# A change to a kernel

A Trainium2 kernel in raw Bass. Each change is traced through the code before it is run; then its result is given, and at the end why.

## The inputs

From the reference program:

~~~python
D_MODEL = 1024
BATCH = 1
SEQ = 512
DEPTH = 1
DEC_BATCH = 1
DEC_SEQ = 256
PAST_LEN = 128
A_HEADS = 4
A_HD = 64
A_VD = 2 * A_HD
A_ROT = A_HD // 4
A_THETA = 500000.0
Q_BLOCK = 128
R_HEADS = 4
R_DK = 64
R_DV = 2 * R_DK
R_CHUNK = 128
R_THETA = 10000.0
N_GROUPS = 4
EXPERTS_PER_GROUP = 8
N_EXPERTS = N_GROUPS * EXPERTS_PER_GROUP
TOP_K = 2
D_EXPERT = 512
EXPERT_BLOCK = 256
EPS = 1e-6
A_QK_W = A_HEADS * 2 * A_HD
A_V_W = A_HEADS * A_VD
R_QK_W = R_HEADS * R_DK
R_V_W = R_HEADS * R_DV
IN_WIDTHS = (A_QK_W, A_QK_W, A_V_W, R_QK_W, R_QK_W, R_V_W, R_V_W, D_MODEL, D_MODEL)
D_IN = sum(IN_WIDTHS)
kernel_name = 'hybrid_diffattn_retention_hmoe'
_drawn_inputs = setup_inputs
def setup_inputs(seed: int = 0) -> dict:
    key = jax.random.key(seed)
    ks = jax.random.split(key, 24)
    f32 = jnp.float32
    def nrm(k, shape, scale):
        return jax.random.normal(k, shape, f32) * scale
    base_decay = jnp.log(-jnp.log1p(-(2.0 ** (-5.0 - jnp.arange(R_HEADS, dtype=f32)))))
    return {
        'x_prompt': nrm(ks[0], (BATCH, SEQ, D_MODEL), 1.0),
        'x_sample': nrm(ks[1], (DEC_BATCH, DEC_SEQ, D_MODEL), 1.0),
        'attn_norm_g': 1.0 + nrm(ks[2], (DEPTH, D_MODEL), 0.02),
        'w_in': nrm(ks[3], (DEPTH, D_MODEL, D_IN), D_MODEL ** -0.5),
        'lam_q1': nrm(ks[4], (DEPTH, A_HD), 0.1),
        'lam_k1': nrm(ks[5], (DEPTH, A_HD), 0.1),
        'lam_q2': nrm(ks[6], (DEPTH, A_HD), 0.1),
        'lam_k2': nrm(ks[7], (DEPTH, A_HD), 0.1),
        'subln_g': 1.0 + nrm(ks[8], (DEPTH, A_VD), 0.02),
        'ret_decay_f': base_decay[None, :] + nrm(ks[9], (DEPTH, R_HEADS), 0.05),
        'ret_decay_b': base_decay[None, :] + nrm(ks[10], (DEPTH, R_HEADS), 0.05),
        'w_pa': nrm(ks[11], (DEPTH, A_V_W, D_MODEL), A_V_W ** -0.5),
        'w_pb': nrm(ks[12], (DEPTH, R_V_W, D_MODEL), R_V_W ** -0.5),
        'w_out': nrm(ks[13], (DEPTH, D_MODEL, D_MODEL), D_MODEL ** -0.5),
        'ffn_norm_g': 1.0 + nrm(ks[14], (DEPTH, D_MODEL), 0.02),
        'w_rg': nrm(ks[15], (DEPTH, D_MODEL, N_GROUPS), D_MODEL ** -0.5),
        'b_rg': nrm(ks[16], (DEPTH, N_GROUPS), 0.01),
        'w_re': nrm(ks[17], (DEPTH, N_GROUPS, D_MODEL, EXPERTS_PER_GROUP), D_MODEL ** -0.5),
        'b_re': nrm(ks[18], (DEPTH, N_GROUPS, EXPERTS_PER_GROUP), 0.01),
        'w1': nrm(ks[19], (DEPTH, N_EXPERTS, D_MODEL, D_EXPERT), D_MODEL ** -0.5),
        'w3': nrm(ks[20], (DEPTH, N_EXPERTS, D_MODEL, D_EXPERT), D_MODEL ** -0.5),
        'w2': nrm(ks[21], (DEPTH, N_EXPERTS, D_EXPERT, D_MODEL), D_EXPERT ** -0.5),
        'final_norm_g': 1.0 + nrm(ks[22], (D_MODEL,), 0.02),
    }
def setup_inputs(seed=0):
    import zlib
    import numpy as np
    out = dict(_drawn_inputs(seed))
    spreads = {}
    factors = {'subln_g': 2.948,
     'b_rg': 15.713,
     'b_re': 7.74,
     'final_norm_g': 22.544,
     'ffn_norm_g': 2.703}
    for name, (base, spread) in spreads.items():
        noise = np.random.default_rng([zlib.crc32(name.encode()), seed]).standard_normal(out[name].shape)
        drawn = base * np.exp(spread * noise) if base else spread * noise
        out[name] = jnp.asarray(drawn.astype(out[name].dtype))
    for name, factor in factors.items():
        out[name] = (out[name] * factor).astype(out[name].dtype)
    return out
~~~

## The kernel

This version passes the check below. Parts that the changes do not touch are left out, as marked.

~~~python
from contextlib import ExitStack
import concourse.bass as bass
from concourse import mybir
F32 = mybir.dt.float32
F32R = mybir.dt.float32r
I32 = mybir.dt.int32
U32 = mybir.dt.uint32
ALU = mybir.AluOpType
ACT = mybir.ActivationFunctionType
AX = mybir.AxisListType
P = 128
D = 1024
KC = D // P
SEQS = (512, 256)
T = sum(SEQS)
NT = T // P
H = 4
HD = 64
VD = 128
D_IN = 5120
NCH = D_IN // 512
C_Q, C_V, C_R, C_VR, C_GR, C_GA, C_GB = 0, 1024, 1536, 2048, 2560, 3072, 4096
NG, EPG = 4, 8
NE = NG * EPG
FF = 512
CAP = 128
# ... lines 27 to 32 stand in the diff
RELW = 7 * P
PIECE = 2048
RAWS = 6
HLS = 4
ZP = 2 * NCH
PP = 8
PRE = ZP + PP
# ... lines 40 to 73 left out
def hybrid_layer(nc, A):
    ctx = ExitStack()
    base = (nc.sbuf_base + 63) // 64 * 64
    RAW_O, HL_O, D_O, E_O = 0, 48 * KB, 112 * KB, 160 * KB
    def at(name, off, shape, dt=F32):
        return nc.alloc_sbuf_tensor_at(name, shape, dt, offset=base + off)
    raw = [at(f"raw{s}", RAW_O + s * 8 * KB, [P, PIECE]) for s in range(RAWS)]
    whi = [at(f"whi{s}", HL_O + s * 8 * KB, [P, PIECE], F32R) for s in range(HLS)]
    wlo = [at(f"wlo{s}", HL_O + (HLS + s) * 8 * KB, [P, PIECE], F32R) for s in range(HLS)]
    xTh = at("xTh", D_O, [P, KC, T], F32R)
    xTl = at("xTl", D_O + 24 * KB, [P, KC, T], F32R)
    oTh = [at(f"oTh{b}", D_O + b * 12 * KB, [P, H, T], F32R) for b in range(2)]
    oTl = [at(f"oTl{b}", D_O + (2 + b) * 12 * KB, [P, H, T], F32R) for b in range(2)]
# ... lines 87 to 93 left out
    def small(name, shape, dt=F32):
        n = 4
        for s in shape[1:]:
            n *= s
        t = at(name, off[0], shape, dt)
        off[0] += (n + 31) // 32 * 32
        return t
    gn1 = small("gn1", [P, KC])
# ... lines 102 to 105 left out
    lamv = small("lamv", [P, 4])
# ... lines 107 to 109 left out
    sume = small("sume", [P, 2, 2])
    rc = small("rc", [P, 2, 2])
    gates = small("gates", [P, 2, NT])
    slotf = small("slotf", [P, 2, NT])
    sloti = small("sloti", [P, 2, NT], U32)
    idxt = small("idxt", [P, NB + 1], I32)
# ... lines 116 to 121 stand in the diff
    FREE = 212800 - F_O
    assert FREE >= 36 * KB + 2400, FREE
    xin = at("xin", F_O, [P, NT, D])
# ... lines 125 to 131 stand in the diff
    zqk = [at("zqk0", F_O, [P, 4, 1024]), at("zqk1", RAW_O, [P, 2, 1024])]
    zr = [at("zr0", F_O + 16 * KB, [P, 4, 512]), at("zr1", RAW_O + 8 * KB, [P, 2, 512])]
    zv = [at("zv0", HL_O + 24 * KB, [P, 4, 512]), at("zv1", RAW_O + 12 * KB, [P, 2, 512])]
    zvr = [at("zvr0", HL_O + 32 * KB, [P, 4, 512]), at("zvr1", RAW_O + 16 * KB, [P, 2, 512])]
    zgr = [at("zgr0", HL_O + 40 * KB, [P, 4, 512]), at("zgr1", RAW_O + 20 * KB, [P, 2, 512])]
    silu = [at("silu0", HL_O + 48 * KB, [P, 4, 512]), at("silu1", HL_O + 56 * KB, [P, 2, 512])]
# ... lines 138 to 141 left out
    prob = [at(f"prob{s}", F_O + s * 4 * KB, [P, 2, 512]) for s in range(2)]
    att = [at(f"att{s}", F_O + 8 * KB + s * 2 * KB, [P, 512]) for s in range(2)]
    attT = [at(f"attT{s}", F_O + 12 * KB + s * 2 * KB, [P, 512]) for s in range(2)]
    smk = [at(f"smk{s}", F_O + 16 * KB + s * 2 * KB, [P, 512]) for s in range(2)]
    oun = at("oun", F_O + 20 * KB, [P, 4, 512])
    yun = at("yun", F_O + 28 * KB, [P, 4, 512])
    mg = at("mg", F_O, [P, NT, D])
    gat = [at(f"gat{s}", F_O + (24 + 4 * s) * KB, [P, 2, 512]) for s in range(2)]
    prd = [at(f"prd{s}", F_O + 32 * KB + s * 2 * KB, [P, 512]) for s in range(2)]
# ... lines 151 to 171 left out
    XT_O = D_O
# ... lines 173 to 178 left out
    xg = at("xg", XT_O + 40 * KB, [P, D])
    ystage = at("ystage", XT_O + 44 * KB, [P, D])
    ehi = whi + [at(f"whi{s}", F_O + s % 4 * 8 * KB, [P, PIECE], F32R) for s in (4, 5)]
    elo = wlo + [at(f"wlo{s}", F_O + (2 + s % 4) * 8 * KB, [P, PIECE], F32R) for s in (4, 5)]
# ... lines 183 to 186 left out
    ps = [ctx.enter_context(nc.psum_tensor(f"ps{i}", [P, 512], F32)) for i in range(8)]
# ... lines 188 to 191 left out
    z_d = nc.dram_tensor("z_scratch", [T, D_IN], F32, kind="Internal").ap()
    xn_d = nc.dram_tensor("xn_scratch", [T, D], F32, kind="Internal").ap()
    y_d = nc.dram_tensor("y_scratch", [NB * CAP, D], F32, kind="Internal").ap()
    def sem(name):
        return ctx.enter_context(nc.semaphore(name))
    with ctx:
        s_cst = sem("s_cst")
# ... lines 199 to 201 left out
        s_raw = [sem(f"s_raw{s}") for s in range(RAWS)]
        s_hi = sem("s_hi")
        s_lo = sem("s_lo")
# ... lines 205 to 210 left out
        s_nth = sem("s_nth")
        s_ntc = sem("s_ntc")
        s_ntl = sem("s_ntl")
# ... lines 214 to 217 left out
        s_zlv = [sem(f"s_zlv{s}") for s in range(2)]
# ... lines 219 to 223 left out
        s_rotv = sem("s_rotv")
        s_rotp = sem("s_rotp")
# ... lines 226 to 233 stand in the diff
        s_qT = sem("s_qT")
        s_qTc = sem("s_qTc")
# ... lines 236 to 238 left out
        s_a = sem("s_a")
# ... lines 240 to 242 left out
        s_oc = sem("s_oc")
# ... lines 244 to 251 left out
        s_gl = [sem(f"s_gl{s}") for s in range(2)]
        s_gs = sem("s_gs")
        s_pm = sem("s_pm")
        s_mgd = sem("s_mgd")
# ... lines 256 to 263 left out
        s_rr = sem("s_rr")
        s_rst = [sem(f"s_rst{s}") for s in range(2)]
# ... lines 266 to 278 left out
        s_gx = sem("s_gx")
# ... lines 280 to 284 left out
        s_sgm = sem("s_sgm")
# ... lines 286 to 291 left out
        s_ys = sem("s_ys")
        s_md = sem("s_md")
        s_yz = sem("s_yz")
        s_zr = sem("s_zr")
# ... lines 296 to 307 left out
        w_out = A["w_out"][0].rearrange("(p c) n -> p c n", c=KC)
        w_pab = [A[n][0].rearrange("(h p) n -> p h n", p=P) for n in ("w_pa", "w_pb")]
# ... lines 310 to 315 stand in the diff
        def rotary(eng, link, v, half, cs, sn, tmp):
            groups = v.shape[1]
            x1, x2_ = v[:, :, 0:half], v[:, :, half:2 * half]
            cb, sb = (a.unsqueeze(1).to_broadcast([P, groups, half]) for a in (cs, sn))
            r = [tmp[:, k, :].rearrange("p (g d) -> p g d", d=half) for k in range(4)]
# ... lines 321 to 327 left out
        def _(sp):
            for t in range(2):
                sp.dma_start(xin[:, t, :], x_tiles[t]).then_inc(s_x[t], 16)
            sp.dma_start(cst[:, :], A["consts"]).then_inc(s_cst, 16)
            sp.dma_start(gn1[:, :], A["attn_norm_g"][0].rearrange("(p c) -> p c", c=KC)).then_inc(s_par, 16)
# ... lines 333 to 345 left out
            def z_pieces(i):
                for j in range(4):
                    sp.wait_ge(s_lo, 4 * i + (j - 3))
# ... lines 349 to 351 left out
            def z_rows(s, dst, c0, n, done):
                t0, nt = SEQ_T0[s], SEQ_NT[s]
                rows = z_d[t0 * P:(t0 + nt) * P, :].rearrange("(t p) n -> p t n", p=P)
                sp.dma_start(dst[s][:, :, :], rows[:, :, c0:c0 + n]).then_inc(done[s], 16)
# ... lines 356 to 364 left out
            sp.wait_ge(s_lo, ZP)
# ... lines 366 to 370 left out
            def p_piece(p):
                slot = (3 + p) % RAWS
                dst = raw[slot][:, :].rearrange("p (c n) -> p c n", n=512)
# ... lines 374 to 378 left out
                sp.dma_start(dst, src).then_inc(s_raw[slot], 16)
# ... lines 380 to 384 left out
            sp.wait_ge(s_o, 24)
# ... lines 386 to 408 stand in the diff
                sp.dma_start(wrt[:, :, NG + g * EPG:NG + (g + 1) * EPG],
# ... lines 410 to 413 left out
            for t in range(NT):
                if t == 0:
                    sp.wait_ge(s_mgd, 2 * NT)
# ... lines 417 to 419 left out
            def e_pieces(b, e):
                for j in range(6):
                    sp.wait_ge(s_lo, 6 * b + (PRE - 5 + j))
                    src = e_w[("w1", "w3", "w2")[j // 2]][bass.ds(e, 1), :, (j % 2) * PIECE:(j % 2 + 1) * PIECE]
                    sp.dma_start(raw[j][:, :], src[0]).then_inc(s_raw[j], 16)
            sp.wait_ge(s_lo, PRE)
# ... lines 426 to 440 left out
        def _(pe):
            def split_mm(out, ah, al, bh, bl, first, last):
# ... lines 443 to 450 stand in the diff
                    if n >= 4:
                        pe.wait_ge(s_ntc, n - 3)
                    for c in range(4):
# ... lines 454 to 463 stand in the diff
                        pe.wait_ge(s_zev, n - 3)
                    for j in range(2):
                        s = 2 * m + j
                        if t == 0:
                            pe.wait_ge(s_lo, 4 * i + (s + 1))
                        for k in range(4):
                            c = 4 * j + k
                            mm = split_mm(bank[:, :], xTh[:, c, t * P:(t + 1) * P], xTl[:, c, t * P:(t + 1) * P],
                                          whi[s][:, k * 512:(k + 1) * 512], wlo[s][:, k * 512:(k + 1) * 512],
                                          c == 0, c == KC - 1)
                        if t == NT - 1 and j == 0:
                            mm.then_inc(s_pe, 1)
                    mm.then_inc(s_zmm, 1)
# ... lines 477 to 481 left out
            def to_columns(s):
                for g in range(12):
# ... lines 484 to 488 left out
                    for t in range(SEQ_NT[s]):
                        src = zqk[s][:, t, g * P:(g + 1) * P] if g < 8 else zr[s][:, t, (g - 8) * P:(g - 7) * P]
                        mm = pe.transpose(ps[4 + 2 * (g % 2)][:, t * P:(t + 1) * P], src, ident)
                    mm.then_inc(s_qT, 1)
# ... lines 493 to 502 left out
            def attend(s, i0):
# ... lines 504 to 546 left out
                for n in range(i0, i1):
# ... lines 548 to 550 left out
                    if n == i0:
                        pe.wait_ge(s_zlv[s], 16 * 3)
# ... lines 553 to 555 left out
                    pe.wait_ge(s_a, n + 1)
                    if n >= 1:
                        pe.wait_ge(s_aTc, n)
                    for kt in range(nt):
                        mm = pe.transpose(ps[4][:, kt * P:(kt + 1) * P], att[n % 2][:, kt * P:(kt + 1) * P], ident)
                    mm.then_inc(s_aT, 1)
# ... lines 562 to 568 left out
            pe.wait_ge(s_oc, 16)
# ... lines 570 to 574 left out
            pe.wait_ge(s_oc, 24)
            pe.wait_ge(s_ryc, 8)
            outputs_to_columns(1, 0)
# ... lines 578 to 597 stand in the diff
                        pe.wait_ge(s_mTl, n - 1)
                    for c in range(4):
                        mm = pe.transpose(ps[4 + n % 2][:, c * P:(c + 1) * P], mg[:, t, 4 * j + c::KC], ident)
                    mm.then_inc(s_mT, 1)
            def route_columns(t):
# ... lines 603 to 605 left out
                for j in range(2):
                    for c in range(4):
                        mm = pe.transpose(ps[j][:, c * P:(c + 1) * P], rrow[t % 2][:, 4 * j + c::KC], ident)
                    mm.then_inc(s_rTm, 1)
            def logits(t):
# ... lines 611 to 615 left out
                for c in range(KC):
                    mm = pe.matmul(ps[2][:, 0:NG + NE], rT[:, c, :], wrt[:, c, :],
                                   start=(c == 0), stop=(c == KC - 1))
                mm.then_inc(s_lg, 1)
            merged_to_columns(0)
            for t in range(NT):
# ... lines 622 to 624 left out
                for n in range(2):
                    if t >= 1:
                        pe.wait_ge(s_x2, 2 * t + n - 1)
                    for j in range(2):
                        p = 2 * n + j
                        if t == 0:
                            pe.wait_ge(s_lo, ZP + 4 + p + 1)
# ... lines 632 to 664 left out
            def e_block(b, last):
# ... lines 666 to 686 left out
                for j in range(2):
                    q = 4 + j
                    pe.wait_ge(s_lo, 6 * b + (PRE + q + 1))
                    for n in range(2):
                        for k in range(2):
                            c = 2 * j + k
                            w = slice(k * D + n * 512, k * D + n * 512 + 512)
                            mm = split_mm(ps[6 + n][:, :], hTh[:, c, :], hTl[:, c, :],
                                          ehi[q][:, w], elo[q][:, w], c == 0, c == 3)
                    if j == 0:
                        mm.then_inc(s_pe, 1)
                mm.then_inc(s_y, 1)
# ... lines 699 to 706 left out
        def _(act):
            def hi_piece(slot_raw, use, slot, freed=None):
                act.wait_ge(s_raw[slot_raw], 16 * use)
                if freed is not None:
                    act.wait_ge(*freed)
                act.activation(ehi[slot][:, :], raw[slot_raw][:, :], ACT.Copy).then_inc(s_hi, 1)
            act.wait_ge(s_lame, 1)
            act.activation(lamv[:, 2:4], lamv[:, 0:2], ACT.Exp).then_inc(s_lame, 1)
            act.activation(decay[:, :], decay[:, :], ACT.Exp).then_inc(s_decay, 1)
            for t in range(0, NT, 2):
                act.wait_ge(s_x[t], 16)
# ... lines 718 to 728 stand in the diff
                               junk[:, (n % 2) * 512:(n % 2 + 1) * 512].rearrange("p (c k) -> p c k", k=P),
                               ACT.Copy).then_inc(s_nth, 1)
# ... lines 731 to 753 left out
            act.activation(wdec[:, :, :], wdec[:, :, :], ACT.Exp).then_inc(s_wexp, 1)
            z_step(NCH // 2 - 1, last=True)
            act.wait_ge(s_gsub, 1)
            def columns_out(s):
                S = SEQ_NT[s] * P
                for g in range(12):
# ... lines 760 to 762 left out
                    dst = qkT[:, g // 4, g % 4, 0:S] if g < 8 else rqkT[:, (g - 8) // 2, g % 2, 0:S]
                    act.activation(dst, ps[4 + 2 * (g % 2)][:, 0:S], ACT.Copy).then_inc(s_qTc, 1)
# ... lines 765 to 771 left out
            def attend(s, i0):
                nt = SEQ_NT[s]
                S = nt * P
                i1 = i0 + H * nt
                def exps(n):
                    act.wait_ge(s_mx, n + 1)
                    if n >= 2:
                        act.wait_ge(s_a, n - 1)
# ... lines 780 to 784 left out
                def squares(n):
                    _, h, qt = ITS[n]
                    act.wait_ge(s_oc, n + 1)
                    square(oun[:, qt, h * VD:(h + 1) * VD], 4 * qt + h)
                    if qt == nt - 1:
                        act.wait_ge(s_ryc, 4 * s + h + 1)
                        for t in range(nt):
                            square(yun[:, t, h * VD:(h + 1) * VD], 4 * nt + 4 * t + h)
                exps(i0)
# ... lines 794 to 802 stand in the diff
                    if n >= 2:
                        act.wait_ge(s_o, n - 1)
                    act.activation(attT[n % 2][:, 0:S], ps[4][:, 0:S], ACT.Copy).then_inc(s_aTc, 1)
# ... lines 806 to 815 left out
            def columns_hi(s, b):
                for h in range(H):
                    act.wait_ge(s_oT, 8 * s + 4 * b + h + 1)
                    cols = slice(SEQ_T0[s] * P, (SEQ_T0[s] + SEQ_NT[s]) * P)
                    act.activation(oTh[b][:, h, cols], ps[5 + 2 * (h % 2)][:, 0:SEQ_NT[s] * P], ACT.Copy,
                                   scale=gsub[:, 0:1] if b == 0 else 1.0).then_inc(s_oTh, 1)
# ... lines 822 to 829 left out
            for p in range(2):
# ... lines 831 to 833 left out
                hi_piece((3 + p) % RAWS, [6, 1][p], p)
            columns_hi(1, 0)
# ... lines 836 to 848 stand in the diff
                for j in range(2):
                    n = 2 * t + j
# ... lines 851 to 863 left out
            for t in range(NT):
# ... lines 865 to 869 left out
                if t >= 2:
                    act.wait_ge(s_rst[t % 2], 16 * (t // 2))
# ... lines 872 to 877 left out
            act.activation(gq[:, 1, :, :], gq[:, 0, :, :], ACT.Exp).then_inc(s_re, 1)
            act.activation(v6[:, 3, :], v6[:, 2, :], ACT.Exp).then_inc(s_re, 1)
# ... lines 880 to 890 left out
            def e_block(b, last):
# ... lines 892 to 896 left out
                act.activation(sg[:, :], ps[0][:, :], ACT.Sigmoid).then_inc(s_sgm, 1)
# ... lines 898 to 907 left out
                act.wait_ge(s_ys, 16 * b + 16)
                for n in range(2):
                    act.activation(ystage[:, n * 512:(n + 1) * 512], ps[6 + n][:, :], ACT.Copy).then_inc(s_yc, 1)
# ... lines 911 to 919 stand in the diff
                e_block(b, last=False)
# ... lines 921 to 927 left out
        def _(dve):
            n_link = [0]
            def link(ins):
                n_link[0] += 1
                ins.then_inc(s_dv, 1)
                dve.wait_ge(s_dv, n_link[0])
            def lo_piece(slot_raw, slot, q):
                dve.wait_ge(s_hi, q)
                dve.tensor_tensor(elo[slot][:, :], raw[slot_raw][:, :], ehi[slot][:, :].bitcast(F32),
                                  ALU.subtract).then_inc(s_lo, 1)
# ... lines 938 to 947 left out
            for k in range(2):
                link(dve.tensor_tensor_reduce(out=lamr[:, 2 * k, :], in0=lamr[:, 2 * k, :], in1=lamr[:, 2 * k + 1, :],
                                              scale=1.0, scalar=0.0, op0=ALU.mult, op1=ALU.add,
# ... lines 951 to 959 left out
            for t in range(1, NT, 2):
                dve.wait_ge(s_x[t], 16)
                link(dve.tensor_tensor_reduce(out=rt_sq[:, :], in0=xin[:, t, :], in1=xin[:, t, :], scale=1.0, scalar=0.0,
                                              op0=ALU.mult, op1=ALU.add, accum_out=ssq[:, t:t + 1]))
# ... lines 964 to 986 stand in the diff
                link(dve.tensor_tensor(wdec[:, h, :], wdec[:, h, :], junk[:, 0:RELW], ALU.add))
            dve.sem_inc(s_warg, 1)
            with dve.Fori(1, NCH // 2 - 1) as i:
                z_lo(i)
            z_lo(NCH // 2 - 1)
# ... lines 992 to 1000 left out
            def attend(s, i0):
                nt = SEQ_NT[s]
                S = nt * P
                i1 = i0 + H * nt
                def maxes(n):
                    b = 2 * (n % 2)
                    dve.wait_ge(s_sc, n + 1)
                    dve.tensor_reduce(mx[:, n % 2, 0:1], ps[b][:, 0:S], AX.X, ALU.max)
                    link(dve.tensor_reduce(mx[:, n % 2, 1:2], ps[b + 1][:, 0:S], AX.X, ALU.max))
                    dve.tensor_scalar(nm[:, n % 2, :], mx[:, n % 2, :], -HD ** -0.5, None,
                                      ALU.mult).then_inc(s_mx, 1)
                def weights(n):
# ... lines 1013 to 1024 stand in the diff
                    if n >= 2:
                        dve.wait_ge(s_ry, n - 1)
                    dve.scalar_tensor_tensor(out=smk[n % 2][:, 0:S], in0=ps[6][:, 0:S], scalar=HD ** -0.5,
                                             in1=wdec[:, h, (3 - kt) * P:(3 - kt) * P + S],
                                             op0=ALU.mult, op1=ALU.mult).then_inc(s_rm, 1)
# ... lines 1030 to 1037 stand in the diff
                                        ps[7][:, 0:S].rearrange("p (t v) -> p t v", v=VD)).then_inc(s_ryc, 1)
                maxes(i0)
                for n in range(i0, i1):
                    weights(n)
                    if n + 1 < i1:
                        maxes(n + 1)
# ... lines 1044 to 1052 stand in the diff
                w = 8 * nt
                dve.wait_ge(s_osq, w if s == 0 else 32 + w)
                rsqrt(0, w, VD, link)
                dve.sem_inc(s_rstd2, 1)
                dve.wait_ge(s_silu, s + 1)
                for h in range(H):
# ... lines 1059 to 1064 left out
            def columns_lo(s, b):
                for h in range(H):
# ... lines 1067 to 1069 left out
                    dve.scalar_tensor_tensor(out=oTl[b][:, h, cols], in0=ps[5 + 2 * (h % 2)][:, 0:SEQ_NT[s] * P],
                                             scalar=gsub[:, 0:1] if b == 0 else 1.0,
                                             in1=oTh[b][:, h, cols].bitcast(F32),
                                             op0=ALU.mult, op1=ALU.subtract).then_inc(s_oTl, 1)
# ... lines 1074 to 1082 left out
            for p in range(2):
                lo_piece((3 + p) % RAWS, p, ZP + p + 1)
            columns_lo(1, 0)
# ... lines 1086 to 1109 stand in the diff
                    n = 2 * t + j
                    dve.wait_ge(s_mTh, n + 1)
                    dve.tensor_tensor(mTl[t % 2][:, 4 * j:4 * j + 4, :].rearrange("p c k -> p (c k)"),
                                      ps[4 + n % 2][:, :],
                                      mTh[t % 2][:, 4 * j:4 * j + 4, :].rearrange("p c k -> p (c k)").bitcast(F32),
                                      ALU.subtract).then_inc(s_mTl, 1)
            def route_logits(t):
                dve.wait_ge(s_lg, t + 1)
                dve.tensor_tensor(lg[:, t, :], ps[2][:, 0:NG + NE], brt[:, :], ALU.add).then_inc(s_rx, 1)
            merged_lo(0)
            for t in range(NT):
# ... lines 1121 to 1123 left out
                for n in range(2):
                    dve.wait_ge(s_w, 2 * t + n + 1)
                    dve.tensor_tensor(x2[:, t, n * 512:(n + 1) * 512], ps[6 + n][:, :],
                                      xres[:, n * 512:(n + 1) * 512], ALU.add).then_inc(s_x2, 1)
# ... lines 1128 to 1162 left out
            link(dve.scalar_tensor_tensor(out=sel[:, :, :], in0=A1[:, :, :], scalar=-BIG, in1=sel[:, :, :],
                                          op0=ALU.mult, op1=ALU.add))
# ... lines 1165 to 1170 stand in the diff
            dve.wait_ge(s_rk, 1)
            cnt = ps[3][:, NT * NE:(NT + 1) * NE]
# ... lines 1173 to 1178 stand in the diff
            a, d = 0, 1
            while d < NE:
                link(dve.tensor_tensor(run[:, 1 - a, Z0:], run[:, a, Z0:], run[:, a, Z0 - d:Z0 + NE - d], ALU.add))
# ... lines 1182 to 1224 left out
            def x_lo(n):
                for j in range(2):
                    dve.wait_ge(s_eTh, n * 2 + (j + 1))
                    dve.tensor_tensor(eTl[:, 4 * j:4 * j + 4, :].rearrange("p c k -> p (c k)"), ps[2 + j][:, :],
                                      eTh[:, 4 * j:4 * j + 4, :].rearrange("p c k -> p (c k)").bitcast(F32),
                                      ALU.subtract).then_inc(s_eTl, 1)
            def e_lo(b, j):
                lo_piece(j, j, 6 * b + (PRE + j + 1))
            def e_block(b, last):
                if not last:
                    e_lo(b + 1, 0)
                dve.wait_ge(s_sgm, b + (2 * NT + 1))
# ... lines 1237 to 1246 left out
                dve.tensor_tensor(hTl[:, :, :].rearrange("p c k -> p (c k)"), ps[4][:, :],
                                  hTh[:, :, :].rearrange("p c k -> p (c k)").bitcast(F32),
                                  ALU.subtract).then_inc(s_hTl, 1)
# ... lines 1250 to 1260 stand in the diff
            e_block(nb - 1, last=True)
            def last_norm(t0):
                dve.wait_ge(s_sq3, t0 + 2)
                rsqrt(t0, t0 + 2, D, link)
# ... lines 1265 to 1267 left out
            for t in range(NT):
# ... lines 1269 to 1271 left out
                dve.scalar_tensor_tensor(out=x2[:, t, :], in0=ya[t][1][:, :], scalar=gates[:, 1, t:t + 1],
                                         in1=x2[:, t, :], op0=ALU.mult, op1=ALU.add).then_inc(s_c2, 1)
                if t == 2:
                    dve.wait_ge(s_gf, 16)
                if t >= 2 and t % 2 == 0:
                    last_norm(t - 2)
# ... lines 1278 to 1288 stand in the diff
                               zst[u % 4][:, :]).then_inc(s_zst[u % 4], 16)
            with pool.Fori(0, NCH // 2) as i:
# ... lines 1291 to 1293 left out
            def link(ins):
                n_link[0] += 1
                ins.then_inc(s_pl, 1)
                pool.wait_ge(s_pl, n_link[0])
            def rotary_r(s, t):
                for k in range(2):
                    rotary(pool, link, zr[s][:, t, k * 256:(k + 1) * 256].rearrange("p (g d) -> p g d", d=HD), 32,
# ... lines 1301 to 1312 stand in the diff
                       C("cosA")[:, t * 8:(t + 1) * 8], C("sinA")[:, t * 8:(t + 1) * 8], rt_p)
# ... lines 1314 to 1332 stand in the diff
                gather(b)
            pool.wait_ge(s_ys, 16 * nb + 16)
            pool.wait_ge(s_gx, 16 * nb)
            pool.sem_inc(s_md, 1)
            for t in range(NT):
                for k in range(2):
                    pool.indirect_dma_start(out=ya[t][k][:, :], out_offset=None, in_=y_d,
                                            in_offset=bass.IndirectOffsetOnAxis(ap=sloti[:, k, t:t + 1], axis=0)
# ... lines 1341 to 1361 left out
~~~

## The check

Each version is built for the chip and then run in the instruction-level simulator with its race detector on. The run must end, and the outputs must be finite and agree with the reference within bounds. A version can fail by a data race, a semaphore race, a deadlock, NaN or inf, wrong values, a read of memory that it has not written, or a refusal by the build. The simulator fills memory that was never written with NaN and refuses most reads of bytes that still belong to an earlier tile. The race detector takes semaphore waits and drains, with what follows from them, as order. Queue order serves between TensorE's matmuls and transposes, except in the row-tile case below; on another engine it does not order a compute instruction's write after an earlier compute instruction's read, whatever the distance. It also counts as data races, when nothing orders them, two engines on one PSUM bank and 32-partition quadrant, reads included; two matmuls from different row tiles of one tiling mode into one bank and quadrant; and two Pool instructions in which different Q7 cores both read or both write the same 16 partitions, the cores being counted from each operand's start partition. A wait on an engine's compute instruction covers its earlier compute instructions. Most reads of SBUF or PSUM bytes last written under another tensor's name are refused, padding included.

## Change 1, to the kernel above

~~~diff
--- before.py
+++ after.py
@@ -27,6 +27,7 @@
 MAXB = T // CAP
 NOV = (2 * T) // (CAP + 1)
 NB = NE + NOV
+HALF = CAP // 2
 EPS = 1e-6
 LAM_INIT = 0.8 - 0.6
 KB = 1024
@@ -116,6 +117,7 @@
     gq = small("gq", [P, 4, NT, NG])
     v6 = small("v6", [P, 9, NT])
     nbi = small("nbi", [1, 16], I32)
+    full = small("full", [1, NB], I32)
     idxb = small("idxb", [P, 1], I32)
     sdum = small("sdum", [P, 1])
     F_O = off[0]
@@ -125,7 +127,7 @@
     zst = [at(f"zst{s}", F_O + 24 * KB + s * 2 * KB, [P, 512]) for s in range(4)]
     junk = at("junk", F_O + 32 * KB, [P, D])
     rt_sq = at("rt_sq", F_O + 24 * KB, [P, D])
-    zrow = at("zrow", F_O + 37 * KB, [P, 256])
+    zrow = at("zrow", F_O + 36 * KB, [P, 512])
     lamr = at("lamr", F_O + 36 * KB, [P, 4, HD])
     rt_v = at("rt_v", F_O + 32 * KB, [P, 4, 128])
     rt_p = at("rt_p", F_O + 36 * KB, [P, 4, 128])
@@ -226,8 +228,6 @@
         s_pl = sem("s_pl")
         s_osq = sem("s_osq")
         s_sg = sem("s_sg")
-        s_sg1 = sem("s_sg1")
-        s_sg2 = sem("s_sg2")
         s_silu = sem("s_silu")
         s_rstd2 = sem("s_rstd2")
         s_ony = sem("s_ony")
@@ -310,6 +310,7 @@
         e_w = {"w1": A["w1"][0].rearrange("e (p c) f -> e p (c f)", c=KC),
                "w3": A["w3"][0].rearrange("e (p c) f -> e p (c f)", c=KC),
                "w2": A["w2"][0].rearrange("e (p c) n -> e p (c n)", c=4)}
+        ZEROS = [(1, e, e + 8) for e in range(0, NE, 8)] + [(0, NE, NB), (1, NE, NB)]
         SEQ_T0 = (0, 4)
         SEQ_NT = (4, 2)
         ITS = [(s, h, qt) for s in range(2) for h in range(H) for qt in range(SEQ_NT[s])]
@@ -386,23 +387,24 @@
             sp.wait_ge(s_silu, 2)
             for p in range(3, 6):
                 p_piece(p)
-            def gate_half(t, m):
-                if t == 0:
+            def gate_half(k):
+                m, t = k // NT, k % NT
+                if k == 0:
                     sp.wait_ge(s_oTl, 16)
-                else:
-                    sp.wait_ge(s_mgd, 2 * t + m - 1)
+                if k >= 2:
+                    sp.wait_ge(s_mgd, k - 1)
                 rows = z_d[t * P:(t + 1) * P, C_GA:C_GA + 2 * D].rearrange("p (b n) -> p b n", b=2)
-                sp.dma_start(gat[m][:, :, :], rows[:, :, m * 512:(m + 1) * 512]).then_inc(s_gl[m], 16)
+                sp.dma_start(gat[k % 2][:, :, :], rows[:, :, m * 512:(m + 1) * 512]).then_inc(s_gl[k % 2], 16)
             for k in range(4):
                 sp.wait_ge(s_zst[k], 16 * NCH * NT // 4)
-            for t in range(NT):
-                for m in range(2):
-                    gate_half(t, m)
-                if t == 0:
+            for k in range(2 * NT):
+                gate_half(k)
+                if k == 1:
                     for p in range(6, 8):
                         sp.wait_ge(s_lo, ZP + p - 5)
                         p_piece(p)
             sp.wait_ge(s_mgd, 2 * NT)
+            sp.wait_ge(s_yz, 16 * len(ZEROS))
             sp.dma_start(g2[:, :], A["ffn_norm_g"].partition_broadcast(P)[:, 0, :]).then_inc(s_rp, 16)
             sp.dma_start(wrt[:, :, 0:NG], A["w_rg"][0].rearrange("(p c) g -> p c g", c=KC)).then_inc(s_rp, 16)
             for g in range(NG):
@@ -443,8 +445,7 @@
                 pe.matmul(out, ah, bh, start=first, stop=False)
                 pe.matmul(out, ah, bl, start=False, stop=False)
                 return pe.matmul(out, al, bh, start=False, stop=last)
-            pe.wait_ge(s_cst, 16)
-            for t in range(NT):
+            def input_columns(t):
                 pe.wait_ge(s_xs, t + 1)
                 for j in range(2):
                     n = 2 * t + j
@@ -454,10 +455,15 @@
                         mm = pe.transpose(ps[4 + n % 4][:, c * P:(c + 1) * P],
                                           xin[:, t, 4 * j + c::KC], ident)
                     mm.then_inc(s_nT, 1)
-            pe.wait_ge(s_nth, 2 * NT)
-            pe.wait_ge(s_ntl, 2 * NT)
+            pe.wait_ge(s_cst, 16)
+            input_columns(0)
             def z_chunk(i, m):
                 for t in range(NT):
+                    if isinstance(i, int) and m == 0:
+                        if t + 1 < NT:
+                            input_columns(t + 1)
+                        pe.wait_ge(s_nth, 2 * t + 2)
+                        pe.wait_ge(s_ntl, 2 * t + 2)
                     bank = ps[(6 * m + t) % 4]
                     n = 12 * i + 6 * m + t
                     if not (isinstance(i, int) and i == 0 and 6 * m + t < 4):
@@ -578,20 +584,19 @@
             outputs_to_columns(1, 1)
             pe.wait_ge(s_oTh, 16)
             pe.wait_ge(s_oTl, 16)
-            for t in range(NT):
-                for m in range(4):
-                    n = 4 * t + m
-                    if n >= 4:
-                        pe.wait_ge(s_pm, n - 3)
-                    if t == 0:
-                        pe.wait_ge(s_lo, ZP + m + 1)
-                    for h in range(H):
-                        mm = split_mm(ps[n % 4][:, :], oTh[m % 2][:, h, t * P:(t + 1) * P],
-                                      oTl[m % 2][:, h, t * P:(t + 1) * P], whi[m][:, h * 512:(h + 1) * 512],
-                                      wlo[m][:, h * 512:(h + 1) * 512], h == 0, h == H - 1)
-                    mm.then_inc(s_gs, 1)
+            for n in range(4 * NT):
+                t, m = n % (2 * NT) // 2, n // (2 * NT) * 2 + n % 2
+                if n >= 4:
+                    pe.wait_ge(s_pm, n - 3)
+                if t == 0:
+                    pe.wait_ge(s_lo, ZP + m + 1)
+                for h in range(H):
+                    mm = split_mm(ps[n % 4][:, :], oTh[m % 2][:, h, t * P:(t + 1) * P],
+                                  oTl[m % 2][:, h, t * P:(t + 1) * P], whi[m][:, h * 512:(h + 1) * 512],
+                                  wlo[m][:, h * 512:(h + 1) * 512], h == 0, h == H - 1)
+                mm.then_inc(s_gs, 1)
             def merged_to_columns(t):
-                pe.wait_ge(s_mgd, 2 * NT)
+                pe.wait_ge(s_mgd, NT + t + 1)
                 for j in range(2):
                     n = 2 * t + j
                     if n >= 2:
@@ -718,11 +723,11 @@
                 if t >= 2:
                     act.wait_ge(s_sq, t // 2)
                 act.activation(junk[:, :], xin[:, t, :], ACT.Square, accum_out=ssq[:, t:t + 1]).then_inc(s_sq, 1)
+            for q in range(2):
+                hi_piece(q, 1, q)
             act.wait_ge(s_rstd1, 1)
             for t in range(NT):
                 act.mul(xin[:, t, :], xin[:, t, :], rstd[:, t:t + 1]).then_inc(s_xs, 1)
-            for q in range(2):
-                hi_piece(q, 1, q)
             for n in range(2 * NT):
                 act.wait_ge(s_ntc, n + 1)
                 act.activation(xTh[:, 4 * (n % 2):4 * (n % 2) + 4, (n // 2) * P:(n // 2 + 1) * P],
@@ -794,9 +799,10 @@
                 for n in range(i0, i1):
                     if n + 1 < i1:
                         exps(n + 1)
-                    if n == i0 + 2:
-                        act.wait_ge(s_zlv[s], 16 * 3)
-                        act.activation(silu[s][:, :, :], zgr[s][:, :, :], ACT.Exp, scale=-1.0).then_inc(s_sg, 1)
+                    if n == 2:
+                        for q in range(2):
+                            act.wait_ge(s_zlv[q], 16 * 3)
+                            act.activation(silu[q][:, :, :], zgr[q][:, :, :], ACT.Sigmoid).then_inc(s_sg, 1)
                     if n >= i0 + 2:
                         squares(n - 2)
                     act.wait_ge(s_aT, n + 1)
@@ -836,13 +842,16 @@
             columns_hi(1, 1)
             for p in range(2, 4):
                 hi_piece((3 + p) % RAWS, [1, 6][p - 2], p)
-            for t in range(NT):
-                for m in range(2):
-                    act.wait_ge(s_gl[m], 16 * (t + 1))
-                    act.activation(gat[m][:, :, :], gat[m][:, :, :], ACT.Sigmoid).then_inc(s_sgm, 1)
-            for p in range(4, 8):
-                hi_piece((3 + p) % RAWS, [6, 6, 7, 2][p - 4], p % 4,
-                         (s_gs, 4 * (NT - 1) + p - 3))
+            def out_hi(p):
+                hi_piece((3 + p) % RAWS, [6, 6, 7, 2][p - 4], p % 4, (s_gs, (p // 2 - 1) * 2 * NT - (p + 1) % 2))
+            for k in range(2 * NT):
+                act.wait_ge(s_gl[k % 2], 16 * (k // 2 + 1))
+                act.activation(gat[k % 2][:, :, :], gat[k % 2][:, :, :], ACT.Sigmoid).then_inc(s_sgm, 1)
+                if k == NT + 1:
+                    out_hi(4)
+                    out_hi(5)
+            out_hi(6)
+            out_hi(7)
             def e_hi0(j):
                 hi_piece(j, (7, 7, 7, 8, 3, 2)[j], j)
             def merged_hi(t):
@@ -911,9 +920,13 @@
                 if not last:
                     e_hi(b + 1, 5)
                 act.wait_ge(s_yc, 2 * b + 4)
-                act.dma_start(y_d[bass.ds(b * CAP, CAP), :], ystage[:, :]).then_inc(s_ys, 16)
+                f = act.value_load(full[0:1, bass.ds(b, 1)], min_val=0, max_val=1)
+                with act.If(f > 0):
+                    act.dma_start(y_d[bass.ds(b * CAP, CAP), :], ystage[:, :]).then_inc(s_ys, 16)
+                with act.If(f < 1):
+                    act.dma_start(y_d[bass.ds(b * CAP, HALF), :], ystage[0:HALF, :]).then_inc(s_ys, 16)
             x_hi(0)
-            act.wait_ge(s_yz, 16 * NOV)
+            act.wait_ge(s_yz, 16 * len(ZEROS))
             act.sem_inc(s_ys, 16)
             act.sem_inc(s_yc, 2)
             with act.Fori(0, nb - 1) as b:
@@ -964,23 +977,30 @@
             dve.wait_ge(s_sq, NT // 2)
             rsqrt(0, NT, D, link)
             dve.sem_inc(s_rstd1, 1)
-            for n in range(2 * NT):
-                t, j = n // 2, n % 2
+            for j in range(2):
+                lo_piece(j, j, j + 1)
+            def half_columns(n):
+                return junk[:, n % 2 * 512:(n % 2 + 1) * 512].rearrange("p (c k) -> p c k", k=P)
+            def input_gain(n):
                 dve.wait_ge(s_nT, n + 1)
                 if n >= 2:
                     dve.wait_ge(s_ntl, n - 1)
                     dve.wait_ge(s_nth, n - 1)
-                half = junk[:, j * 512:(j + 1) * 512].rearrange("p (c k) -> p c k", k=P)
-                dve.tensor_tensor(half, ps[4 + n % 4][:, :].rearrange("p (c k) -> p c k", k=P),
-                                  gn1[:, 4 * j:4 * j + 4].unsqueeze(2).to_broadcast([P, 4, P]),
+                dve.tensor_tensor(half_columns(n), ps[4 + n % 4][:, :].rearrange("p (c k) -> p c k", k=P),
+                                  gn1[:, 4 * (n % 2):4 * (n % 2) + 4].unsqueeze(2).to_broadcast([P, 4, P]),
                                   ALU.mult).then_inc(s_ntc, 1)
+            input_gain(0)
+            for n in range(2 * NT):
+                if n + 1 < 2 * NT:
+                    input_gain(n + 1)
                 dve.wait_ge(s_nth, n + 1)
-                sl = (slice(None), slice(4 * j, 4 * j + 4), slice(t * P, (t + 1) * P))
-                dve.tensor_tensor(xTl[sl], half, xTh[sl].bitcast(F32), ALU.subtract).then_inc(s_ntl, 1)
+                sl = (slice(None), slice(4 * (n % 2), 4 * (n % 2) + 4), slice(n // 2 * P, (n // 2 + 1) * P))
+                dve.tensor_tensor(xTl[sl], half_columns(n), xTh[sl].bitcast(F32), ALU.subtract).then_inc(s_ntl, 1)
+            for j in range(2, 4):
+                lo_piece(j, j, j + 1)
             def z_lo(i):
                 for j in range(4):
                     lo_piece(j, j, 4 * i + (j + 1))
-            z_lo(0)
             for h in range(H):
                 link(dve.tensor_scalar(wdec[:, h, :], C("rel"), 0.0, decay[:, h:h + 1], ALU.max, ALU.mult))
                 link(dve.tensor_scalar(junk[:, 0:RELW], C("rel"), 0.0, decay[:, 4 + h:5 + h], ALU.min, ALU.mult))
@@ -1013,12 +1033,13 @@
                     dve.wait_ge(s_ex, n + 1)
                     if n >= 2:
                         dve.wait_ge(s_aT, n - 1)
+                        dve.wait_ge(s_oc, n - 1)
                     link(dve.reciprocal(rc[:, n % 2, :], sume[:, n % 2, :]))
-                    link(dve.tensor_tensor(rc[:, n % 2, 1:2], rc[:, n % 2, 1:2], lamv[:, 0:1], ALU.mult))
-                    pr = prob[n % 2]
-                    link(dve.tensor_scalar(pr[:, 1, 0:S], pr[:, 1, 0:S], rc[:, n % 2, 1:2], None, ALU.mult))
-                    dve.scalar_tensor_tensor(out=att[n % 2][:, 0:S], in0=pr[:, 0, 0:S], scalar=rc[:, n % 2, 0:1],
-                                             in1=pr[:, 1, 0:S], op0=ALU.mult, op1=ALU.add).then_inc(s_a, 1)
+                    link(dve.scalar_tensor_tensor(out=rc[:, n % 2, 1:2], in0=rc[:, n % 2, 1:2], scalar=lamv[:, 0:1],
+                                                  in1=sume[:, n % 2, 0:1], op0=ALU.mult, op1=ALU.mult))
+                    dve.scalar_tensor_tensor(out=att[n % 2][:, 0:S], in0=prob[n % 2][:, 1, 0:S],
+                                             scalar=rc[:, n % 2, 1:2], in1=prob[n % 2][:, 0, 0:S],
+                                             op0=ALU.mult, op1=ALU.add).then_inc(s_a, 1)
                 def decayed(n):
                     _, h, kt = ITS[n]
                     dve.wait_ge(s_rs, n + 1)
@@ -1030,8 +1051,8 @@
                 def outputs(n):
                     _, h, qt = ITS[n]
                     dve.wait_ge(s_o, n + 1)
-                    dve.tensor_copy(oun[:, qt, h * VD:(h + 1) * VD],
-                                    ps[5][:, (n % 4) * VD:(n % 4 + 1) * VD]).then_inc(s_oc, 1)
+                    dve.tensor_scalar(oun[:, qt, h * VD:(h + 1) * VD], ps[5][:, (n % 4) * VD:(n % 4 + 1) * VD],
+                                      rc[:, n % 2, 0:1], None, ALU.mult).then_inc(s_oc, 1)
                     if qt == nt - 1:
                         dve.wait_ge(s_ry, n + 1)
                         dve.tensor_copy(yun[:, 0:nt, h * VD:(h + 1) * VD],
@@ -1044,9 +1065,6 @@
                     decayed(n)
                     if n > i0:
                         outputs(n - 1)
-                    if n == i0 + 5:
-                        dve.wait_ge(s_sg1, s + 1)
-                        dve.reciprocal(silu[s][:, :, :], silu[s][:, :, :]).then_inc(s_sg2, 1)
                 outputs(i1 - 1)
             def normalise(s):
                 nt = SEQ_NT[s]
@@ -1086,24 +1104,25 @@
             columns_lo(1, 1)
             for p in range(2, 4):
                 lo_piece((3 + p) % RAWS, p, ZP + p + 1)
-            for t in range(NT):
-                for m in range(4):
-                    n = 4 * t + m
-                    g = gat[m // 2][:, m % 2, :]
-                    dst = mg[:, t, (m // 2) * 512:(m // 2) * 512 + 512]
-                    if m % 2 == 0:
-                        dve.wait_ge(s_sgm, 2 * t + m // 2 + 1)
-                    dve.wait_ge(s_gs, n + 1)
-                    if m % 2 == 0:
-                        dve.tensor_tensor(dst, ps[n % 4][:, :], g, ALU.mult).then_inc(s_pm, 1)
-                    else:
-                        k = 2 * t + m // 2
-                        if k >= 2:
-                            dve.wait_ge(s_mgd, k - 1)
-                        dve.tensor_tensor(prd[k % 2][:, :], ps[n % 4][:, :], g, ALU.mult).then_inc(s_pm, 1)
-                        dve.wait_ge(s_pm, n + 1)
-                        dve.tensor_tensor(dst, dst, prd[k % 2][:, :], ALU.add).then_inc(s_mgd, 1)
-            for p in range(4, 8):
+            for n in range(4 * NT):
+                k, b = n // 2, n % 2
+                g = gat[k % 2][:, b, :]
+                dst = mg[:, k % NT, k // NT * 512:k // NT * 512 + 512]
+                if b == 0:
+                    dve.wait_ge(s_sgm, k + 1)
+                dve.wait_ge(s_gs, n + 1)
+                if b == 0:
+                    dve.tensor_tensor(dst, ps[n % 4][:, :], g, ALU.mult).then_inc(s_pm, 1)
+                else:
+                    if k >= 2:
+                        dve.wait_ge(s_mgd, k - 1)
+                    dve.tensor_tensor(prd[k % 2][:, :], ps[n % 4][:, :], g, ALU.mult).then_inc(s_pm, 1)
+                    dve.wait_ge(s_pm, n + 1)
+                    dve.tensor_tensor(dst, dst, prd[k % 2][:, :], ALU.add).then_inc(s_mgd, 1)
+                if n == 2 * NT + 5:
+                    for p in range(4, 6):
+                        lo_piece((3 + p) % RAWS, p % 4, ZP + p + 1)
+            for p in range(6, 8):
                 lo_piece((3 + p) % RAWS, p % 4, ZP + p + 1)
             def merged_lo(t):
                 for j in range(2):
@@ -1165,6 +1184,7 @@
             pick(A2[:, :, :], sel[:, :, :], v6[:, 6, :])
             link(dve.tensor_tensor(Ab[:, :, :], A1[:, :, :], A2[:, :, :], ALU.add))
             dve.sem_inc(s_Ab, 1)
+            dve.memset(full[:, :], 1)
             link(dve.memset(run[:, :, :], 0.0))
             link(dve.tensor_tensor(v6[:, 2, :], v6[:, 6, :], v6[:, 5, :], ALU.subtract))
             dve.sem_inc(s_re, 1)
@@ -1173,6 +1193,7 @@
             over = bt[:, 0:NE * (MAXB - 1)].rearrange("p (e j) -> p e j", j=MAXB - 1)
             link(dve.tensor_tensor(over, cnt.unsqueeze(2).to_broadcast([P, NE, MAXB - 1]),
                                    C("thr").unsqueeze(1).to_broadcast([P, NE, MAXB - 1]), ALU.is_gt))
+            dve.tensor_scalar(full[0:1, 0:NE], cnt[0:1, :], float(HALF), None, ALU.is_gt)
             link(dve.tensor_reduce(nov[:, :], over, AX.X, ALU.add))
             Z0 = NE // 2
             link(dve.tensor_copy(run[:, 0, Z0:], nov[:, :]))
@@ -1250,11 +1271,11 @@
                 if not last:
                     for j in (2, 3, 4, 5):
                         e_lo(b + 1, j)
-            for j in range(3):
+            dve.wait_ge(s_lo, PRE + 4)
+            dve.wait_ge(s_rst[0], 16 * NT // 2)
+            for j in range(4, 6):
                 e_lo(0, j)
             x_lo(0)
-            for j in range(3, 6):
-                e_lo(0, j)
             dve.sem_inc(s_h, 1)
             with dve.Fori(0, nb - 1) as b:
                 e_block(b, last=False)
@@ -1278,11 +1299,6 @@
             last_norm(NT - 2)
         @block.gpsimd
         def _(pool):
-            pool.memset(zrow[:, :], 0.0).then_inc(s_zr, 1)
-            pool.wait_ge(s_zr, 1)
-            for b in range(NE, NB):
-                pool.dma_start(y_d[b * CAP:(b + 1) * CAP, :].rearrange("p (r c) -> p r c", c=256),
-                               zrow[:, :].unsqueeze(1).to_broadcast([P, D // 256, 256])).then_inc(s_yz, 16)
             def z_store(i, u):
                 pool.wait_ge(s_zev, 12 * i + (u + 1))
                 pool.dma_start(z_d[(u % 6) * P:(u % 6 + 1) * P, bass.ds(i * 1024 + (u // 6) * 512, 512)],
@@ -1301,12 +1317,9 @@
                            C("cosR")[:, t * 32:(t + 1) * 32], C("sinR")[:, t * 32:(t + 1) * 32], rt_p)
             def silu_steps(s):
                 pool.wait_ge(s_sg, s + 1)
-                pool.tensor_scalar(silu[s][:, :, :], silu[s][:, :, :], 1.0, None, ALU.add).then_inc(s_sg1, 1)
-                pool.wait_ge(s_sg2, s + 1)
                 pool.tensor_tensor(silu[s][:, :, :], silu[s][:, :, :], zgr[s][:, :, :], ALU.mult).then_inc(s_silu, 1)
             silu_steps(0)
             pool.wait_ge(s_zlq[1], 32)
-            pool.wait_ge(s_yz, 16 * NOV)
             pool.wait_ge(s_warg, 1)
             for t in range(2):
                 rotary(pool, link, zqk[1][:, t, :].rearrange("p (g d) -> p g d", d=HD), 8,
@@ -1314,19 +1327,38 @@
                 rotary_r(1, t)
             pool.sem_inc(s_rotp, 1)
             silu_steps(1)
+            pool.memset(zrow[:, :], 0.0).then_inc(s_zr, 1)
+            pool.wait_ge(s_zr, 1)
+            halves = y_d.rearrange("(e h r) n -> h e (r n)", h=2, r=HALF)
+            for h, e0, e1 in ZEROS:
+                pool.dma_start(halves[h, e0:e1].rearrange("e (p c) -> p e c", c=512),
+                               zrow[:, :].unsqueeze(1).to_broadcast([P, e1 - e0, 512])).then_inc(s_yz, 16)
             for t in range(NT):
                 pool.wait_ge(s_rr, t + 1)
                 pool.dma_start(xn_d[t * P:(t + 1) * P, :], rrow[t % 2][:, :]).then_inc(s_rst[t % 2], 16)
+            for j in range(4):
+                pool.wait_ge(s_hi, PRE + j + 1)
+                pool.tensor_tensor(elo[j][:, :], raw[j][:, :], ehi[j][:, :].bitcast(F32),
+                                   ALU.subtract).then_inc(s_lo, 1)
             for k in range(2):
                 pool.wait_ge(s_rst[k], 16 * NT // 2)
             pool.wait_ge(s_nb, 1)
             nb = pool.value_load(nbi[0:1, 0:1], min_val=NE, max_val=NB)
+            def rows_in(n):
+                pool.indirect_dma_start(out=xg[0:n, :], out_offset=None, in_=xn_d,
+                                        in_offset=bass.IndirectOffsetOnAxis(ap=idxb[0:n, 0:1], axis=0)).then_inc(s_gx, 16)
             def gather(b):
                 pool.tensor_copy(idxb[:, :], idxt[:, bass.ds(b, 1)]).then_inc(s_ic, 1)
                 pool.wait_ge(s_ic, b + 1)
                 pool.sem_inc(s_idx, 1)
-                pool.indirect_dma_start(out=xg[:, :], out_offset=None, in_=xn_d,
-                                        in_offset=bass.IndirectOffsetOnAxis(ap=idxb[:, 0:1], axis=0)).then_inc(s_gx, 16)
+                if isinstance(b, int):
+                    rows_in(CAP)
+                else:
+                    f = pool.value_load(full[0:1, bass.ds(b, 1)], min_val=0, max_val=1)
+                    with pool.If(f > 0):
+                        rows_in(CAP)
+                    with pool.If(f < 1):
+                        rows_in(HALF)
             gather(0)
             with pool.Fori(1, nb) as b:
                 pool.wait_ge(s_eT, 2 * b)
~~~

### Trace

1. The hunks, in order:
   - Constant `HALF = 64`; new small tensor `full` [1, NB] I32; `zrow` becomes [P, 512] at F_O+36 KB.
   - `s_sg1` and `s_sg2` removed; `ZEROS` added.
   - SP gate loads run half-major, plus a wait on `s_yz`.
   - PE `input_columns` is interleaved with `z_chunk(0, 0)`; the gate matmuls are reordered; `merged_to_columns` waits on NT+t+1.
   - ACT: first two hi pieces earlier, Sigmoid for both sequences at n == 2, `out_hi`, conditional stores of y.
   - DVE: skewed input gains, lo pieces moved, new softmax algebra, reordered gate products, `full` written, block-0 lo pieces 4 and 5 only.
   - Pool: zeroing later and by halves, lo pieces 0 to 3 of block 0, conditional gathers.

2. Space. NOV = 1536 // 129 = 11, NB = 43, so `full` takes 172 bytes, rounded to 192. The builder asserts FREE >= 39264. `zrow` ends at F_O + 38912, inside that. The total of the smalls cannot be formed from the printed lines.

3. Does `zrow` collide with `rt_p` or `lamr`? It overlaps both. Its memset now follows `silu_steps(1)`, after every Pool rotary. `rotary` receives `link`, which waits after each linked instruction; its body is left out. `lamr` was finished before `s_warg`, on which Pool waits. Afterwards `prd` and `yun` end at F_O+36 KB, below it. Before the routing loads SP waits `s_yz` 96 = 16·6. The old `s_yz` wait ahead of the rotary has no purpose left.

4. Zero shapes. `halves` is [2, 43, 65536]; 65536 = 128·512, so each DMA is [128, e, 512] on both sides. The list covers the second halves of blocks 0–31 and both halves of 32–42. ACT waits 96 before any store of y, which closes write-after-write.

5. Start of the z phase: can it deadlock? PE issues columns(0), then columns(1), then waits `s_nth`, `s_ntl` >= 2. DVE at n=1 calls `input_gain(2)`, which needs `s_nT` 3; columns(1) has been issued. At t=4 PE issues columns(5) (n=10, 11, needing `s_ntc` 7 and 8), before waiting `s_zev` 1. So ACT can finish its twelve `s_nth` steps before it evacuates z. At t=5 PE waits 12 and 12. Weights for m=0 need `s_lo` 1 and 2, which DVE now gives before the gains; m=1 needs 3 and 4, given after. No cycle appears.

6. `junk` halves: gain(n+1) writes the half last read for n-1, after waiting `s_ntl` >= n and `s_nth` >= n. Both readers are covered. The read of half n follows `s_nth` n+1, which follows `s_ntc` n+1. Bank 4+n%4 is rewritten only after `s_ntc` n-3. z uses banks 0–3. The guard `isinstance(i, int)` would repeat columns if PE's last trip were peeled with an integer; those call lines are left out and no printed line shows it.

7. Softmax. Old: p0/s0 + λp1/s1. New: rc1·λ·s0 multiplies p1, p0 is added, and `outputs` multiplies by rc0 = 1/s0. These are equal. `rc[n % 2]` is overwritten at n after `s_oc` >= n-1, so outputs(n-2) has read it. `sume[n % 2]` is overwritten by ACT's exps(n+2) after `s_a` n+1. At n=16 the wait of 15 is already met. The `outputs` instruction has one PSUM input, legal on VectorE.

8. Silu. Sigmoid(z)·z replaces the four-stage form. `silu1` at HL_O+56 KB is wlo[3], idle like `silu0`'s wlo[2]. Does the earlier `s_silu` 2 release SP too soon onto `zv1` and `zvr1`? SP waits `s_o` 24 first, and the old silu at n=21 did not cover n=23 either; the early value is covered by `s_o` 24 for PE's reads of `zv1` and by `s_ry` 24 for those of `zvr1`, and `zgr1`'s readers are covered by `s_silu` itself. The SP lines loading `zgr1` are left out; Pool's printed wait for `s_zlq[1]` during sequence 0 agrees with early loading.

9. Gates. n=0: t=0, m=0; n=11: t=5, m=1; n=12: t=0, m=2; n=23: t=5, m=3. DVE takes k=n//2, gat[k%2], branch b, mg tile k%6, half k//6, the same mapping as m. SP's k=2 waits `s_mgd` 1, freeing gat[0]. out_hi thresholds: p=4 → 11 (last m=0 is n=10), p=5 → 12, p=6 → 23, p=7 → 24. All are exact.

10. Order there: ACT does out_hi(4) after sigmoid 7. PE's gs 12 needs `s_pm` 8, which needs `s_sgm` 4. DVE's lo pieces come after n=17 (k=8), needing sigmoid 8, issued after out_hi(5). No cycle. Columns of merged tile t need k=t and k=6+t, hence `s_mgd` t+7 = NT+t+1. `mTh`'s address is left out.

11. Block-0 lo pieces. Pool waits `s_hi` PRE+1..PRE+4 and raises `s_lo` to PRE+4; DVE waits that before 4 and 5. Earlier DVE increments precede, because `s_rr` NT follows x2, whose matmuls waited on `s_lo` PRE. The write to elo[0..3] follows ACT's write of the same slot's hi half, which was read by the same output matmuls. ACT's `x_hi(0)` is followed by no block-0 hi piece, so DVE's lo-before-x_lo order cannot starve. For elo[4..5] DVE adds `s_rst[0]` 48; whether `rrow[1]` lies under F_O+16..32 KB is left out. Pool reads only SBUF, as the Trainium skill's PSUM page requires of GpSimd.

12. `full`. The memset to 1 is followed by a linked instruction before the count compare overwrites 0..31, so the two writes are ordered. Both readers come after `nb` is published. A count of 64 or less uses ranks 0..63 only; overflow blocks keep 1.

13. Partial gather: rows 64..127 of `xg` were written by gather(0), always full, so no NaN is read. Those rows give finite junk, not stored. Exactly one of the two Ifs fires, so `s_gx` and `s_ys` still rise 16 per block, matching 16·nb and 16·nb+16. The waits are for complete DMAs, as the skill's DMA page asks. The `ystage` reuse wait is unchanged.

14. Weighing: no printed line yields a fault. The riskiest new access is the DVE write of elo[4..5] over staging rows, closed by `dve.wait_ge(s_rst[0], 16 * NT // 2)` as far as it is shown. Residual risk lies in hidden addresses and the assert on space. A pass is forecast.

Verdict before the run: it passes the check (chance of passing: 77 in 100).

### Result

The version passed the check.

## Why change 1 passed

A near version failed with a data race:

~~~text
RaceCondition: Single-core race (core 0)
WRITE(wlo5_171) without proper synchronization with prior op READ(rrow0_141) that updates s_rst0 to 48, but this WRITE only waited on s_rst0 >= 32. The prior op is SDMA packets on SWDGE queue 0 (qPoolDynamic) engines 0,1,2,3,4,5,6,7,8,9,10,11,12,13,14,15 (#70 on engine 0).
Prior Instruction I-5649 :  PL DMACopy wait:S[s_rr]>=5 out=[dt.float32@xn_scratch_set+524288:[[1024, 128], [1, 1024]]] in=[dt.float32@rrow0_141_set:[[1024, 128], [1, 1024]]] queue=qPoolDynamic mode=Copy oob_is_err=True cce_op=AluOpType.bypass single_packet=False ant_dge_precooked=False  update:S[s_rst0]+=16
[cut]
~~~

From that version to this one:

~~~diff
--- before.py
+++ after.py
@@ -1273,4 +1273,5 @@
                         e_lo(b + 1, j)
             dve.wait_ge(s_lo, PRE + 4)
+            dve.wait_ge(s_rst[0], 16 * NT // 2)
             for j in range(4, 6):
                 e_lo(0, j)
~~~

The easiest break is DVE's block-0 lo pieces. `elo[5]` is `wlo5` at F_O+24 KB. The near version's message pairs a write to it with SDMA's read of `rrow0`, so those bytes overlap. The read is Pool's store to `xn_d`, whose third completion on `s_rst[0]` (tiles 0, 2, 4) brings it to 48.

Before the change, `e_lo(0, 4)` and `e_lo(0, 5)` came after `x_lo(0)`. Its `s_eTh` wait likely led back through the transposes of `xg` to `gather(0)`, which Pool issued only after waiting `16 * NT // 2` on both `s_rst`. The change puts the two pieces ahead of `x_lo(0)`.

What then precedes them is `dve.wait_ge(s_lo, PRE + 4)`. Pool raises `s_lo` after issuing the stores but before waiting for them, so this shows issue and not completion. The message's "only waited on s_rst0 >= 32" fits ACT's wait at t = 4, `16 * (t // 2)` = 32, as the likely source.

The added `dve.wait_ge(s_rst[0], 16 * NT // 2)` waits for 48 and closes the pair. The deciding rule is the skill's DMA page: only the full completion count shows that a DMA is done. The message applies it to a read of the source.

On a chip. No chip run of this version is shown, and a pass in the simulator leaves that open.

The trace in hindsight. The forecast was right. Step 11 decided it, with step 14: the trace named the write of `elo[4..5]` over the staging rows as the riskiest access and the `s_rst[0]` wait for 48 as its guard, which is the pair in the near version's message. The trace did not say that the old order had `x_lo(0)` ahead of these pieces. Steps 2, 6, 8, 10, 11 and 12 rested partly on left-out lines: the space total, the peeled z call, the loads of `zgr1`, the address of `mTh`, the place of `rrow[1]` and the publishing of `nb`. The pass settles these doubts for the checker.

To carry over. When a write into reused staging memory is moved ahead of the step that used to wait for the DMAs reading it, check that the remaining waits reach the full completion count of those DMAs, since a semaphore raised after the issue but before waiting for them does not by itself show completion.
